# A change to a kernel

A Trainium2 kernel in Tile. Each change is traced through the code before it is run; then its result is given, and at the end why.

## The inputs

From the reference program:

~~~python
D_MODEL = 2048
BATCH = 1
SEQ = 1024
DEPTH = 1
ATT_HEADS = 8
ATT_QK_DIM = 64
ATT_V_DIM = 2 * ATT_QK_DIM
D_ATT = ATT_HEADS * ATT_V_DIM
D_ATT_QK = ATT_HEADS * 2 * ATT_QK_DIM
Q_BLOCK = 128
D_SSM = D_MODEL // 2
SSM_GROUP = 16
SSM_GROUPS = D_SSM // SSM_GROUP
SSM_STATE = 64
DT_MIN = 1e-3
DT_MAX = 1e-1
IN_SIZES = (D_ATT_QK, D_ATT_QK, D_ATT, D_ATT, D_SSM, D_SSM, D_MODEL, D_MODEL)
N_IN = sum(IN_SIZES)
RMS_EPS = 1e-6
kernel_name = "hybrid_diffattn_s5_gated_block"
_drawn_inputs = setup_inputs
def setup_inputs(seed: int = 0) -> dict:
    key = jax.random.key(seed)
    ks = jax.random.split(key, 24)
    f32 = jnp.float32
    L = DEPTH
    def nrm(k, shape, std):
        return jax.random.normal(k, shape, f32) * std
    n_idx = jnp.arange(SSM_STATE, dtype=f32)
    lam_re = -0.5 + nrm(ks[10], (L, SSM_GROUPS, SSM_STATE), 0.01)
    lam_im = math.pi * n_idx[None, None, :] + nrm(ks[11], (L, SSM_GROUPS, SSM_STATE), 0.01)
    log_dt = jax.random.uniform(ks[12], (L, SSM_GROUPS), f32,
                                minval=math.log(DT_MIN), maxval=math.log(DT_MAX))
    return {
        "x": jax.random.normal(ks[0], (BATCH, SEQ, D_MODEL), f32),
        "ln_gain": 1.0 + nrm(ks[1], (L, D_MODEL), 0.02),
        "w_in": nrm(ks[2], (L, D_MODEL, N_IN), D_MODEL ** -0.5),
        "q_norm_gain": 1.0 + nrm(ks[3], (L, ATT_QK_DIM), 0.02),
        "k_norm_gain": 1.0 + nrm(ks[4], (L, ATT_QK_DIM), 0.02),
        "lambda_q1": nrm(ks[5], (L, ATT_QK_DIM), 0.1),
        "lambda_k1": nrm(ks[6], (L, ATT_QK_DIM), 0.1),
        "lambda_q2": nrm(ks[7], (L, ATT_QK_DIM), 0.1),
        "lambda_k2": nrm(ks[8], (L, ATT_QK_DIM), 0.1),
        "subln_gain": 1.0 + nrm(ks[9], (L, ATT_V_DIM), 0.02),
        "ssm_lambda_re": lam_re,
        "ssm_lambda_im": lam_im,
        "ssm_log_dt": log_dt,
        "ssm_b_re": nrm(ks[13], (L, SSM_GROUPS, SSM_STATE, SSM_GROUP), (2.0 * SSM_GROUP) ** -0.5),
        "ssm_b_im": nrm(ks[14], (L, SSM_GROUPS, SSM_STATE, SSM_GROUP), (2.0 * SSM_GROUP) ** -0.5),
        "ssm_c_re": nrm(ks[15], (L, SSM_GROUPS, SSM_GROUP, SSM_STATE), (2.0 * SSM_STATE) ** -0.5),
        "ssm_c_im": nrm(ks[16], (L, SSM_GROUPS, SSM_GROUP, SSM_STATE), (2.0 * SSM_STATE) ** -0.5),
        "ssm_d": 1.0 + nrm(ks[17], (L, D_SSM), 0.1),
        "w_glu": nrm(ks[18], (L, D_SSM, D_SSM), D_SSM ** -0.5),
        "b_glu": nrm(ks[19], (L, D_SSM), 0.01),
        "w_proj_att": nrm(ks[20], (L, D_ATT, D_MODEL), D_ATT ** -0.5),
        "w_proj_ssm": nrm(ks[21], (L, D_SSM, D_MODEL), D_SSM ** -0.5),
        "w_out": nrm(ks[22], (L, D_MODEL, D_MODEL), D_MODEL ** -0.5),
    }
def setup_inputs(seed=0):
    import zlib
    import numpy as np
    out = dict(_drawn_inputs(seed))
    spreads = {}
    factors = {'ln_gain': 4.846,
     'q_norm_gain': 8.0,
     'k_norm_gain': 8.0,
     'lambda_q1': 200.0,
     'lambda_q2': 3.864,
     'lambda_k2': 5.941,
     'subln_gain': 38.651,
     'ssm_lambda_re': 64.0,
     'ssm_lambda_im': 61.696,
     'ssm_log_dt': 62.12,
     'ssm_b_re': 64.0,
     'ssm_b_im': 64.0,
     'ssm_c_re': 64.0,
     'ssm_c_im': 64.0,
     'ssm_d': 4.386,
     'b_glu': 186.821}
    for name, (base, spread) in spreads.items():
        noise = np.random.default_rng([zlib.crc32(name.encode()), seed]).standard_normal(out[name].shape)
        drawn = base * np.exp(spread * noise) if base else spread * noise
        out[name] = __import__('jax').numpy.asarray(drawn.astype(out[name].dtype))
    for name, factor in factors.items():
        out[name] = (out[name] * factor).astype(out[name].dtype)
    return out
~~~

## The kernel

This version passes the check below. Parts that the changes do not touch are left out, as marked.

~~~python
import math
from contextlib import ExitStack
import concourse.bass as bass
import concourse.tile as tile
from concourse import mybir
from concourse._compat import with_exitstack
from concourse.masks import make_identity
F32 = mybir.dt.float32
F32R = mybir.dt.float32r
I32 = mybir.dt.int32
AF = mybir.ActivationFunctionType
ALU = mybir.AluOpType
AX = mybir.AxisListType
PSUM = bass.MemoryType.PSUM
DRAM = bass.MemoryType.DRAM
P = 128
S = 1024
DM = 2048
H = 8
KT = DM // P
NT = S // P
G = 64
CH = 16
NST = 64
TC = 8
NPAIR = G // 2
NP = 1
WT = 512
EPS = 1e-6
LAM_INIT = 0.8 - 0.6 * math.exp(-0.3 * 0)
NEG = -1.0e30
C_LNG = 0
C_GQ = C_LNG + KT
C_GK = C_GQ + 1
C_SUB = C_GK + 1
C_BGLU = C_SUB + 1
C_LRE = C_BGLU + 8
C_LIM = C_LRE + NPAIR
C_LDT = C_LIM + NPAIR
C_D = C_LDT + NPAIR
N_SMALL = C_D + NPAIR
@with_exitstack
def hybrid_block(ctx: ExitStack, tc: tile.TileContext, x_t, x_n, w_t, w_v, w_glu, w_pa, w_ps,
                 w_out, small, lams, ssm_bc, out, dbg=None):
    nc = tc.nc
    V, A, Q, T, D = nc.vector, nc.scalar, nc.gpsimd, nc.tensor, nc.sync
    const = ctx.enter_context(tc.tile_pool(name="const", bufs=1))
    dram = ctx.enter_context(tc.tile_pool(name="dram", bufs=1, space=DRAM))
    wpool = ctx.enter_context(tc.tile_pool(name="wpool", bufs=3))
    def split(hi, lo, src, eng=None):
        A.activation(hi, src, AF.Copy)
        (eng or V).tensor_tensor(lo, src, hi.bitcast(F32), ALU.subtract)
    def load_w(src, n):
        raw = wpool.tile([P, n, WT // n], F32, name="w_raw", tag="w_raw")
        D.dma_start(raw, src)
        hi = wpool.tile([P, n, WT // n], F32R, name="w_hi", tag="w_hi")
        lo = wpool.tile([P, n, WT // n], F32R, name="w_lo", tag="w_lo")
        split(hi, lo, raw)
        return hi, lo
    def newton_rsqrt(pool, y, v, n):
        s = pool.tile(list(v.shape), F32, name=n + "_s", tag=n + "_s")
        A.activation(s, v, AF.Sqrt)
        V.reciprocal(y, s)
        V.tensor_tensor(s, y, y, ALU.mult)
        V.tensor_tensor(s, s, v, ALU.mult)
        V.tensor_scalar(s, s, -0.5, 1.5, ALU.mult, ALU.add)
        V.tensor_tensor(y, y, s, ALU.mult)
    def exact_exp(pool, out_, x, n):
        sh = list(x.shape)
        xc = pool.tile(sh, F32, name=n + "xc")
        kf = pool.tile(sh, F32, name=n + "kf")
        r = pool.tile(sh, F32, name=n + "r")
        p = pool.tile(sh, F32, name=n + "p")
        ki = pool.tile(sh, I32, name=n + "ki")
# ... lines 75 to 90 left out
    def exact_sincos(pool, sn, cs, th, n):
        sh = list(th.shape)
        def new(m):
            return pool.tile(sh, F32, name=n + m)
# ... lines 95 to 134 left out
        V.tensor_tensor(cs, cs, z, ALU.mult)
    def cmul(eng, ore, oim, are, aim, bre, bim, t1, t2):
        eng.tensor_tensor(t1, are, bre, ALU.mult)
        eng.tensor_tensor(t2, aim, bim, ALU.mult)
        eng.tensor_tensor(ore, t1, t2, ALU.subtract)
        eng.tensor_tensor(t1, are, bim, ALU.mult)
        eng.tensor_tensor(t2, aim, bre, ALU.mult)
        eng.tensor_tensor(oim, t1, t2, ALU.add)
    sm = const.tile([P, N_SMALL], F32, name="sm")
    ident = const.tile([P, P], F32, name="ident")
    idr = const.tile([P, P], F32R, name="idr")
    maskr = const.tile([P, P], F32R, name="maskr")
    ones2 = const.tile([P, 2], F32, name="ones2")
    blk2 = const.tile([P, 2], F32, name="blk2")
    gqk = const.tile([P, 1], F32, name="gqk")
    sub8 = const.tile([P, 1], F32, name="sub8")
    nlam = const.tile([P, 1], F32, name="nlam")
    rstd = const.tile([P, NT], F32, name="rstd")
    qkss = const.tile([P, 32, NT], F32, name="qkss")
    d_q = dram.tile([H, P, S], F32, name="d_q")
    d_k = dram.tile([H, P, S], F32, name="d_k")
    d_v = dram.tile([S, 1024], F32, name="d_v")
    d_za = dram.tile([H, P, S], F32, name="d_za")
    d_zs = dram.tile([8, P, S], F32, name="d_zs")
    d_ga = dram.tile([KT, P, S], F32, name="d_ga")
    d_gs = dram.tile([KT, P, S], F32, name="d_gs")
    d_yg = dram.tile([8, P, S], F32, name="d_yg")
    d_ys = dram.tile([8, P, S], F32, name="d_ys")
    d_ps = dram.tile([KT, P, S], F32, name="d_ps")
    d_o = dram.tile([H, P, S], F32, name="d_o")
    d_row = dram.tile([1, S], F32, name="d_row")
    d_rk = dram.tile([16, S], F32, name="d_rk")
    d_f = dram.tile([H, S], F32, name="d_f")
    d_kz = dram.tile([NPAIR, 32, 256], F32, name="d_kz")
# ... lines 169 to 174 left out
    with tc.tile_pool(name="mk", bufs=1) as mk:
        maskt = mk.tile([P, P], F32, name="maskt")
        V.memset(maskt, 0.0)
        Q.affine_select(out=maskt, in_=maskt, compare_op=ALU.is_ge, fill=NEG, base=0,
                        pattern=[[-1, P]], channel_multiplier=1)
# ... lines 180 to 184 left out
    def act_half(pool, loader):
        ah = [pool.tile([P, 512], F32R, name="ah", tag=f"ah{k}") for k in range(8)]
        al = [pool.tile([P, 512], F32R, name="al", tag=f"al{k}") for k in range(8)]
        for k in range(8):
            loader(k, ah[k], al[k])
        return ah, al
    def proj_half(src, a, ps):
        ah, al = a
        for k in range(8):
            if k % 4 == 0:
                wh, wl = load_w(src[:, k:k + 4], 4)
            for n, (w, b) in enumerate(((wh, ah), (wh, al), (wl, ah))):
                T.matmul(ps, lhsT=w[:, k % 4], rhs=b[k], start=(k == 0 and n == 0), stop=(k == 7 and n == 2))
        return ps
    def glu_half(t, act, psum, tag, ev):
        tk = slice(t * 512, (t + 1) * 512)
        def ld(k, hi, lo):
            r = ev.tile([P, 512], F32, name="r", tag="r")
            D.dma_start(r, d_yg[k, :, tk])
            split(hi, lo, r)
        a = act_half(act, ld)
        for ct in range(8):
            ps = proj_half(w_glu[ct], a, psum.tile([P, 512], F32, name="pg", tag=tag))
            sg = ev.tile([P, 512], F32, name="sg", tag="sg")
            A.activation(sg, ps, AF.Sigmoid, bias=sm[:, C_BGLU + ct:C_BGLU + ct + 1])
            r = ev.tile([P, 512], F32, name="r", tag="r")
            D.dma_start(r, d_yg[ct, :, tk])
            z = ev.tile([P, 512], F32, name="z", tag="z")
            D.dma_start(z, d_zs[ct, :, tk])
            Q.tensor_tensor(r, r, sg, ALU.mult)
            Q.tensor_tensor(r, r, z, ALU.mult)
            D.dma_start(d_ys[ct, :, tk], r)
    with ExitStack() as pa_ctx:
        hpool = pa_ctx.enter_context(tc.tile_pool(name="hpool", bufs=1))
        hh = [hpool.tile([P, S], F32R, name=f"hh{k}") for k in range(KT)]
        hl = [hpool.tile([P, S], F32R, name=f"hl{k}") for k in range(KT)]
        rbc = hpool.tile([P, S], F32, name="rbc")
        ssm_ctx = ExitStack()
        par = ssm_ctx.enter_context(tc.tile_pool(name="par", bufs=1, side="right"))
        acc = pa_ctx.enter_context(tc.tile_pool(name="acc", bufs=4, space=PSUM))
        sps = pa_ctx.enter_context(tc.tile_pool(name="sps", bufs=1, space=PSUM))
        first = load_w(w_t[8, :, 0:4], 4)
        pw = par.tile([P, 2, NPAIR, 9], F32, name="pw")
        coef = par.tile([P, 2, NPAIR], F32, name="coef")
        r8 = par.tile([P, NPAIR], F32, name="r8")
        elo = par.tile([P, 2, NPAIR, 16], F32, name="elo")
        ehi = par.tile([P, 2, NPAIR, 8], F32, name="ehi")
        idc = par.tile([32, CH], F32, name="idc")
        bd = par.tile([P, NP, 2, 32], F32, name="bd")
        cbh = par.tile([P, NP, 2, 256], F32R, name="cbh")
        cbl = par.tile([P, NP, 2, 256], F32R, name="cbl")
        sst = par.tile([P, 2, NP, P], F32, name="sst")
        with tc.tile_pool(name="pro", bufs=1) as pro:
            for k in range(KT):
                xr = pro.tile([P, S], F32, name="xr", tag="xr", bufs=2)
                D.dma_start(xr, x_t[:, k])
                g = sm[:, C_LNG + k:C_LNG + k + 1]
                A.activation(hh[k], xr, AF.Copy, scale=g)
                V.scalar_tensor_tensor(hl[k], xr, g, hh[k].bitcast(F32), ALU.mult, ALU.subtract)
            s2 = pro.tile([P, 2, NT], F32, name="s2")
            ss = pro.tile([P, NT], F32, name="ss")
            for t in range(NT):
                for i in range(2):
                    xn = pro.tile([P, S], F32, name="xn", tag="xn", bufs=2)
                    D.dma_start(xn, x_n[t * P:(t + 1) * P, i * S:(i + 1) * S])
                    A.activation(xn, xn, AF.Square, accum_out=s2[:, i, t:t + 1])
            V.tensor_tensor(ss, s2[:, 0], s2[:, 1], ALU.add)
            V.tensor_scalar(ss, ss, 1.0 / DM, EPS, ALU.mult, ALU.add)
            newton_rsqrt(pro, rstd, ss, "rs")
            rt = sps.tile([NT, P], F32, name="rt", tag="tr", bufs=2)
            T.transpose(rt, rstd, ident)
            rts = pro.tile([NT, P], F32, name="rts")
            V.tensor_copy(rts, rt)
            D.dma_start(d_row.rearrange("o (t p) -> (o t) p", p=P), rts)
            D.dma_start(rbc, d_row.to_broadcast([P, S]))
            lm = pro.tile([P, 4, 64], F32, name="lm")
            D.dma_start(lm, lams.to_broadcast([P, 4, 64]))
            lp = pro.tile([P, 2, 64], F32, name="lp")
            V.tensor_tensor(lp, lm[:, 0:2], lm[:, 2:4], ALU.mult)
            ls = pro.tile([P, 2], F32, name="ls")
            V.tensor_reduce(ls, lp, AX.X, ALU.add)
            le = pro.tile([P, 2], F32, name="le")
            exact_exp(pro, le, ls, "le")
            V.tensor_tensor(nlam, le[:, 1:2], le[:, 0:1], ALU.subtract)
            V.tensor_scalar(nlam, nlam, LAM_INIT, None, ALU.subtract)
            def new(n):
                return pro.tile([P, NPAIR], F32, name=n)
# ... lines 272 to 284 left out
            pt1 = pro.tile([P, NPAIR, 8], F32, name="pt1")
            pt2 = pro.tile([P, NPAIR, 8], F32, name="pt2")
# ... lines 287 to 336 left out
            zz = pro.tile([P, 1, P], F32, name="zz")
            V.memset(zz, 0.0)
            D.dma_start(d_kz.rearrange("a b c -> (a b) c")[:, 0:P].rearrange("(p r) c -> p r c", p=P),
                        zz.to_broadcast([P, 8, P]))
        stg = pa_ctx.enter_context(tc.tile_pool(name="stg", bufs=2))
        sp = ssm_ctx.enter_context(tc.tile_pool(name="sp", bufs=1, side="right"))
        def proj_t(src, pre=None):
            ps = [acc.tile([P, 512], F32, name="acc", tag="acc") for _ in range(2)]
            for k4 in range(0, KT, 4):
                wh, wl = pre if pre is not None and k4 == 0 else load_w(src[:, k4:k4 + 4], 4)
                for j in range(4):
                    k = k4 + j
                    for n, (w, a) in enumerate(((wh, hh), (wh, hl), (wl, hh))):
                        for t in range(2):
                            T.matmul(ps[t], lhsT=w[:, j], rhs=a[k][:, t * 512:(t + 1) * 512],
                                     start=(k == 0 and n == 0), stop=(k == KT - 1 and n == 2))
            return ps
        def ssm_tile(ct, ut):
            unat = sp.tile([P, 8, TC, CH], F32, name="unat", tag="b1")
            utv = ut.rearrange("p (c j) -> p j c", j=TC)
            for b in range(2):
                tp = sps.tile([P, 4, P], F32, name="tp", tag="tr", bufs=2)
# ... lines 359 to 362 left out
            ynat = sp.tile([P, TC, 8, CH], F32, name="ynat", tag="b2")
            for q in range(4):
                ssm_unit(ct, q, unat, ynat)
            yt = sp.tile([P, P, TC], F32, name="yt", tag="b1")
            for b in range(2):
                tp = sps.tile([P, 4, P], F32, name="tp", tag="tr", bufs=2)
# ... lines 369 to 372 left out
        def ssm_unit(ct, q, unat, ynat):
            p0 = ct * 4 + q
            pr = slice(p0, p0 + NP)
            tp = sps.tile([P, 2, P], F32, name="tp", tag="tr", bufs=2)
            for g in range(2):
                T.transpose(tp[:, g], unat[:, 2 * q + g].rearrange("p j c -> p (j c)"), ident)
            uh = sp.tile([P, 2, P], F32R, name="uh")
            ul = sp.tile([P, 2, P], F32R, name="ul")
            split(uh, ul, tp)
            bc = sp.tile([P, NP, 4, CH], F32, name="bc")
            D.dma_start(bc, ssm_bc[:, pr])
            bb = sp.tile([P, 2, NP, CH], F32, name="bb")
            s1 = sp.tile([P, NP, 9, CH], F32, name="s1")
            s2 = sp.tile([P, NP, 9, CH], F32, name="s2")
            cf = [coef[:, i, pr].unsqueeze(2).to_broadcast([P, NP, CH]) for i in range(2)]
            cmul(Q, bb[:, 0], bb[:, 1], bc[:, :, 0], bc[:, :, 1], cf[0], cf[1], s1[:, :, 0], s2[:, :, 0])
            bp = sp.tile([P, 2, NP, TC, CH], F32, name="bp", tag="bp")
# ... lines 390 to 392 left out
            ca = sp.tile([P, 2, NP, 9, CH], F32, name="ca")
# ... lines 394 to 410 left out
            tp = sps.tile([P, NP, 2, 2, 64], F32, name="tp", tag="tr", bufs=2)
# ... lines 412 to 414 left out
            bh = sp.tile([P, 2, P], F32R, name="bh")
            bl = sp.tile([P, 2, P], F32R, name="bl")
            tpf = tp.rearrange("p r g i n -> p (r g) (i n)")
            split(bh, bl, tpf)
            gp = sps.tile([32, NP, P], F32, name="gp", tag="v")
            for r in range(NP):
# ... lines 421 to 423 left out
            gs = sp.tile([32, NP, P], F32, name="gs")
            V.tensor_copy(gs, gp)
            for r in range(NP):
                V.scalar_tensor_tensor(gs[:, r, 0:CH], idc, sm[0:32, C_D + p0 + r:C_D + p0 + r + 1],
                                       gs[:, r, 0:CH], ALU.mult, ALU.add)
            D.dma_start(d_kz[pr, :, P:2 * P].rearrange("r c n -> c r n"), gs)
            kr = sp.tile([P, 2, P], F32, name="kr", tag="bp")
            for g in range(2):
# ... lines 432 to 434 left out
            kh = sp.tile([P, 2, P], F32R, name="kh")
            kl = sp.tile([P, 2, P], F32R, name="kl")
            split(kh, kl, kr, Q)
            vp = sps.tile([P, NP, 2, P], F32, name="vp", tag="v")
# ... lines 439 to 443 left out
            vs = sp.tile([P, 2, NP, P], F32, name="vs")
# ... lines 445 to 452 left out
            ex = sp.tile([P, 2, NP, 8, 16], F32, name="ex")
            eh = [ehi[:, i, pr].unsqueeze(3).to_broadcast([P, NP, 8, 16]) for i in range(2)]
            el = [elo[:, i, pr].unsqueeze(2).to_broadcast([P, NP, 8, 16]) for i in range(2)]
            e1 = sp.tile([P, NP, 8, 16], F32, name="e1", tag="s1")
            e2 = sp.tile([P, NP, 8, 16], F32, name="e2", tag="s2")
# ... lines 458 to 460 left out
            f1 = sp.tile([P, NP, P], F32, name="f1")
            f2 = sp.tile([P, NP, P], F32, name="f2")
            ro = sp.tile([P, 2, NP, P], F32, name="ro")
            V.tensor_tensor(f1, vs[:, 0], er, ALU.mult)
            V.tensor_tensor(f2, vs[:, 1], ei, ALU.mult)
            V.tensor_tensor(ro[:, 0], f1, f2, ALU.add)
            V.tensor_tensor(f1, vs[:, 1], er, ALU.mult)
            V.tensor_tensor(f2, vs[:, 0], ei, ALU.mult)
            V.tensor_tensor(ro[:, 1], f1, f2, ALU.subtract)
# ... lines 470 to 480 left out
            sh = sp.tile([P, 2, NP, P], F32R, name="sh")
            sl = sp.tile([P, 2, NP, P], F32R, name="sl")
            split(sh, sl, sst, Q)
            yp = sps.tile([P, NP, 256], F32, name="yp", tag="y")
# ... lines 485 to 495 left out
            w1 = sp.tile([P, 256], F32, name="w1", tag="ro")
            A.activation(w1, ypf, AF.Square)
            V.tensor_scalar(w1, w1, 0.044715, 1.0, ALU.mult, ALU.add)
            V.tensor_tensor(w1, w1, ypf, ALU.mult)
            A.activation(w1, w1, AF.Sigmoid, scale=2.0 * math.sqrt(2.0 / math.pi))
            V.tensor_tensor(ynat[:, :, 2 * q:2 * q + 2, :].rearrange("p j g c -> p g j c"),
                            w1.rearrange("p (g j c) -> p g j c", g=2, c=CH),
                            yp.rearrange("p r (g j c) -> p (r g) j c", g=2, c=CH), ALU.mult)
        def evac_qk(ps, dst, col):
            for t in range(2):
                st = stg.tile([P, 512], F32, name="st", tag="st", bufs=3)
                A.activation(st, ps[t], AF.Copy)
                D.dma_start(dst[:, t * 512:(t + 1) * 512], st)
                sq = stg.tile([P, 512], F32, name="sq", tag="sq")
                A.activation(sq, ps[t], AF.Square)
                sp_ = sps.tile([P, 4, 2], F32, name="ssp", tag="tr", bufs=2)
                for j in range(4):
                    T.matmul(sp_[:, j], lhsT=sq[:, j * P:(j + 1) * P], rhs=blk2, start=True, stop=True)
                V.tensor_copy(qkss[:, col:col + 2, 4 * t:4 * t + 4], sp_.rearrange("p j c -> p c j"))
        def evac_gate(ps, dst, silu):
            for t in range(2):
                st = stg.tile([P, 512], F32, name="st", tag="st", bufs=3)
                sg = stg.tile([P, 512], F32, name="sg", tag="sq")
                V.tensor_tensor(st, ps[t], rbc[:, t * 512:(t + 1) * 512], ALU.mult)
                A.activation(sg, st, AF.Sigmoid)
                if silu:
                    Q.tensor_tensor(st, st, sg, ALU.mult)
                    D.dma_start(dst[:, t * 512:(t + 1) * 512], st)
                else:
                    D.dma_start(dst[:, t * 512:(t + 1) * 512], sg)
        def do_u(ct):
            ps = proj_t(w_t[ct], None)
            ut = sp.tile([P, S], F32, name="ut", tag="b2")
            for t in range(2):
                V.tensor_tensor(ut[:, t * 512:(t + 1) * 512], ps[t], rbc[:, t * 512:(t + 1) * 512], ALU.mult)
            return ut
        rest = []
        for i in range(8):
            rest += [("q", i), ("k", i), ("za", i), ("zs", i), ("ga", 2 * i), ("ga", 2 * i + 1),
                     ("gs", 2 * i), ("gs", 2 * i + 1)]
        def do_rest(todo, pre=None):
            for kind, i in todo:
                if kind == "q":
                    evac_qk(proj_t(w_t[8 + i], pre), d_q[i], 2 * i)
                    pre = None
                elif kind == "k":
                    evac_qk(proj_t(w_t[16 + i]), d_k[i], 16 + 2 * i)
                elif kind == "za":
                    evac_gate(proj_t(w_t[24 + i]), d_za[i], True)
                elif kind == "zs":
                    evac_gate(proj_t(w_t[32 + i]), d_zs[i], True)
                elif kind == "ga":
                    evac_gate(proj_t(w_t[40 + i]), d_ga[i], False)
                else:
                    evac_gate(proj_t(w_t[56 + i]), d_gs[i], False)
        do_rest([("q", 0), ("k", 0), ("q", 1)], first)
        rest = [r for r in rest if r not in (("q", 0), ("k", 0), ("q", 1))]
        per = 5
        for ct in range(8):
            ut = do_u(ct)
            ssm_tile(ct, ut)
            do_rest(rest[:per])
            rest = rest[per:]
        ssm_ctx.close()
        act = ctx.enter_context(tc.tile_pool(name="act", bufs=1, side="right"))
        do_rest(rest)
        for cb in range(2):
            for th in range(2):
                ps = [acc.tile([P, 512], F32, name="acc", tag="acc") for _ in range(4)]
                for k in range(KT):
                    wh, wl = load_w(w_v[cb, :, k:k + 1], 1)
                    for t in range(4):
                        tt = slice((4 * th + t) * P, (4 * th + t + 1) * P)
                        for n, (a, w) in enumerate(((hh, wh), (hh, wl), (hl, wh))):
                            T.matmul(ps[t], lhsT=a[k][:, tt], rhs=w[:, 0],
                                     start=(k == 0 and n == 0), stop=(k == KT - 1 and n == 2))
                for t in range(4):
                    tt = 4 * th + t
                    st = stg.tile([P, 512], F32, name="st", tag="st", bufs=3)
                    A.activation(st, ps[t], AF.Copy, scale=rstd[:, tt:tt + 1])
                    D.dma_start(d_v[tt * P:(tt + 1) * P, cb * 512:(cb + 1) * 512], st)
        rq = const.tile([P, 32, NT], F32, name="rq")
        r2 = stg.tile([P, 1, NT], F32, name="r2")
        V.tensor_tensor(r2[:, 0], rstd, rstd, ALU.mult)
        V.tensor_scalar(qkss, qkss, 1.0 / 64, None, ALU.mult)
        V.tensor_tensor(qkss, qkss, r2.to_broadcast([P, 32, NT]), ALU.mult)
        V.tensor_scalar(qkss, qkss, EPS, None, ALU.add)
        newton_rsqrt(stg, rq, qkss, "rq")
        r3 = stg.tile([P, 1, NT], F32, name="r3")
        V.tensor_copy(r3[:, 0], rstd)
        V.tensor_tensor(rq, rq, r3.to_broadcast([P, 32, NT]), ALU.mult)
        rkp = sps.tile([P, P], F32, name="rkp", tag="tr", bufs=2)
        T.transpose(rkp, rq[:, 16:32].rearrange("p a t -> p (a t)"), ident)
        rks = stg.tile([P, P], F32, name="rks")
        V.tensor_copy(rks, rkp)
        D.dma_start(d_rk.rearrange("a (t p) -> (a t) p", p=P), rks)
        nrq = const.tile([P, 16, NT], F32, name="nrq")
        V.tensor_scalar(nrq, rq[:, 0:16], -1.0, None, ALU.mult)
        with tc.tile_pool(name="eva", bufs=1, side="right") as eva:
            glu_half(0, act, acc, "acc", eva)
    sums = const.tile([P, H, NT, 2], F32, name="sums")
    ssq = const.tile([P, H, NT], F32, name="ssq")
    ev = ctx.enter_context(tc.tile_pool(name="ev", bufs=2, side="right"))
    with ExitStack() as at:
        kq = at.enter_context(tc.tile_pool(name="kq", bufs=1))
        pp = at.enter_context(tc.tile_pool(name="pp", bufs=2))
        tiny = at.enter_context(tc.tile_pool(name="tiny", bufs=6))
        ssp = at.enter_context(tc.tile_pool(name="ssp", bufs=2, space=PSUM))
        tps = at.enter_context(tc.tile_pool(name="tps", bufs=1, space=PSUM))
        ac2 = at.enter_context(tc.tile_pool(name="ac2", bufs=1, space=PSUM))
        def head(h):
            qs, kh, kl = [], [], []
            for c in range(2):
                qd = kq.tile([P, S], F32, name="qd", tag="qd")
                for e in range(2):
                    D.dma_start(qd[64 * e:64 * e + 64], d_q[h, 64 * c:64 * c + 64])
                q_ = kq.tile([P, S], F32R, name="qs", tag=f"qs{c}", bufs=2)
                A.activation(q_, qd, AF.Copy, scale=gqk)
                V.scalar_tensor_tensor(q_[64:128], qd[64:128], gqk[64:128], q_[64:128].bitcast(F32),
                                       ALU.mult, ALU.subtract)
                kd = kq.tile([P, S], F32, name="kd", tag="kd")
                for e in range(2):
                    D.dma_start(kd[64 * e:64 * e + 64], d_k[h, 64 * c:64 * c + 64])
                rk = kq.tile([P, S], F32, name="rk", tag="rk")
                D.dma_start(rk, d_rk[2 * h + c:2 * h + c + 1].to_broadcast([P, S]))
                Q.tensor_tensor(kd, kd, rk, ALU.mult)
                k1 = kq.tile([P, S], F32R, name="kh", tag=f"kh{c}", bufs=2)
                k2 = kq.tile([P, S], F32R, name="kl", tag=f"kl{c}", bufs=2)
                split(k1, k2, kd)
                qs.append(q_)
                kh.append(k1)
                kl.append(k2)
            vd = kq.tile([P, NT, P], F32, name="vd", tag="vd")
            D.dma_start(vd, d_v[:, h * P:(h + 1) * P].rearrange("(t p) c -> p t c", p=P))
            vh = kq.tile([P, NT, P], F32R, name="vh", tag="vh", bufs=2)
            vl = kq.tile([P, NT, P], F32R, name="vl", tag="vl", bufs=2)
            split(vh, vl, vd)
            for qb in range(2):
                nk = 4 * qb + 4
                wth = pp.tile([P, 8, 512], F32R, name="wth", tag="wth", bufs=1)
                wtl = pp.tile([P, 8, 512], F32R, name="wtl", tag="wtl", bufs=1)
                for t in range(4):
                    tt = 4 * qb + t
                    w = (tt + 1) * P
                    pc = []
                    for c in range(2):
                        sps_ = ssp.tile([P, S], F32, name="s", tag="s")
# ... lines 643 to 650 left out
                        mx = tiny.tile([P, 1], F32, name="mx", tag="mx")
                        V.tensor_reduce(mx, sps_[:, 0:w], AX.X, ALU.max)
                        V.tensor_tensor(mx, mx, nrq[:, 2 * h + c, tt:tt + 1], ALU.mult)
                        pe = pp.tile([P, S], F32, name="pe", tag=f"pe{c}")
                        if c == 0:
                            su = tiny.tile([P, 2], F32, name="su", tag="su")
# ... lines 657 to 661 left out
                    rr = tiny.tile([P, 1], F32, name="rr", tag="rr")
                    V.scalar_tensor_tensor(rr, rs[:, 1:2], su[:, 0:1], nlam, ALU.mult, ALU.mult)
                    V.scalar_tensor_tensor(pc[0][:, 0:w], pc[1][:, 0:w], rr, pc[0][:, 0:w], ALU.mult, ALU.add)
                    for j0 in range(0, tt + 1, 4):
                        n = min(4, tt + 1 - j0)
                        tp = tps.tile([P, 4, P], F32, name="tp", tag="tp", bufs=2)
# ... lines 668 to 671 left out
                op = tps.tile([P, 512], F32, name="op", tag="op")
# ... lines 673 to 678 left out
                os_ = pp.tile([P, 512], F32, name="os", tag="os")
                A.activation(os_, op, AF.Copy)
                D.dma_start(d_o[h, :, qb * 512:(qb + 1) * 512], os_)
                sq = pp.tile([P, 512], F32, name="osq", tag="osq")
                A.activation(sq, op, AF.Square)
                sm_ = tps.tile([P, 4, 2], F32, name="osm", tag="tp", bufs=2)
# ... lines 685 to 689 left out
        fr = tiny.tile([P, H, NT], F32, name="fr", tag="fr", bufs=1)
# ... lines 691 to 696 left out
        fp = tps.tile([64, P], F32, name="fp", tag="tp", bufs=2)
        T.transpose(fp, fr.rearrange("p h t -> p (h t)"), ident)
        fs = tiny.tile([64, P], F32, name="fs", tag="fs", bufs=1)
# ... lines 700 to 702 left out
        for t in range(2):
            tk = slice(t * 512, (t + 1) * 512)
            def ld(k, hi, lo):
                r = ev.tile([P, 512], F32, name="r", tag="r")
                D.dma_start(r, d_ys[k, :, tk])
                split(hi, lo, r)
            a = act_half(act, ld)
            for ct in range(KT):
                ps = proj_half(w_ps[ct], a, ac2.tile([P, 512], F32, name="pc", tag="pc"))
                z = ev.tile([P, 512], F32, name="z", tag="z")
# ... lines 713 to 715 left out
    mg = ctx.enter_context(tc.tile_pool(name="mg", bufs=1))
    po = ctx.enter_context(tc.tile_pool(name="po", bufs=6, space=PSUM))
    ac3 = ctx.enter_context(tc.tile_pool(name="ac3", bufs=2, space=PSUM))
    halves = []
    for t in range(2):
        tk = slice(t * 512, (t + 1) * 512)
        def ld(k, hi, lo):
            r = ev.tile([P, 512], F32, name="r", tag="r")
            D.dma_start(r, d_o[k, :, tk])
            f = ev.tile([P, 512], F32, name="f", tag="sg")
            D.dma_start(f, d_f[k:k + 1, tk].to_broadcast([P, 512]))
            z = ev.tile([P, 512], F32, name="z", tag="z")
            D.dma_start(z, d_za[k, :, tk])
            V.scalar_tensor_tensor(r, r, sub8, f, ALU.mult, ALU.mult)
            V.tensor_tensor(r, r, z, ALU.mult)
            split(hi, lo, r)
        halves.append(act_half(mg if t == 0 else act, ld))
    for t in range(2):
        tk = slice(t * 512, (t + 1) * 512)
        mh, ml = [], []
        for ct in range(KT):
            ps = proj_half(w_pa[ct], halves[t], ac3.tile([P, 512], F32, name="pc", tag="pc"))
            z = ev.tile([P, 512], F32, name="z", tag="z")
            D.dma_start(z, d_ga[ct, :, tk])
            r = ev.tile([P, 512], F32, name="r", tag="r")
# ... lines 741 to 743 left out
            mh.append(mg.tile([P, 512], F32R, name="mh", tag=f"mh{ct}"))
            ml.append(mg.tile([P, 512], F32R, name="ml", tag=f"ml{ct}"))
            split(mh[ct], ml[ct], r)
        for cb in range(4):
            ps = [po.tile([P, 512], F32, name="o", tag="o") for _ in range(4)]
# ... lines 749 to 755 left out
            for i in range(4):
                tt = slice((4 * t + i) * P, (4 * t + i + 1) * P)
                r = ev.tile([P, 512], F32, name="r", tag="r")
# ... lines 759 to 761 left out
    if dbg is not None:
        loc = locals()
        for k, ap in dbg.items():
            D.dma_start(ap, loc[k])
def layout(np, inputs):
    f = {k: np.asarray(v) for k, v in inputs.items()}
    def rep(a):
        return np.concatenate([a, a], axis=0)
    x = f["x"][0]
# ... lines 771 to 774 left out
    cols = np.concatenate([w[:, 4096:5120], w[:, 0:1024], w[:, 1024:2048], w[:, 3072:4096],
                           w[:, 5120:6144], w[:, 6144:8192], w[:, 8192:10240]], axis=1)
    def tiles(m):
        k, n = m.shape
        return m.reshape(k // P, P, n // P, P).transpose(2, 1, 0, 3)
    def wide(m):
        k, n = m.shape
        return m.reshape(k // P, P, n // 512, 512).transpose(2, 1, 0, 3)
    d["w_t"] = tiles(cols)
# ... lines 784 to 787 left out
    d["w_out"] = wide(f["w_out"][0])
    def pairs(a):
        a = a.reshape((NPAIR, 2, NST) + a.shape[2:])
        a = np.moveaxis(a, 0, 2)
        return a.reshape((P,) + a.shape[2:])
# ... lines 793 to 805 left out
_INS = ["x_t", "x_n", "w_t", "w_v", "w_glu", "w_pa", "w_ps", "w_out", "small", "lams", "ssm_bc"]
def kernel(**inputs):
# ... lines 808 to 813 left out
    for name in _INS:
        a = _np.ascontiguousarray(laid[name])
        arrays[f"in_{name}_dram"] = a
        args.append(nc.dram_tensor(f"in_{name}_dram", a.shape, mybir.dt.from_np(a.dtype), kind="ExternalInput").ap())
    args.append(nc.dram_tensor("out_0_dram", (S, DM), F32, kind="ExternalOutput").ap())
# ... lines 819 to 823 left out
~~~

## The check

Each version is built for the chip and then run in the instruction-level simulator with its race detector on. The run must end, and the outputs must be finite and agree with the reference within bounds. A version can fail by a data race, a semaphore race, a deadlock, NaN or inf, wrong values, a read of memory that it has not written, or a refusal by the build. The simulator fills memory that was never written with NaN and refuses most reads of bytes that still belong to an earlier tile. Tile gives a tile its slot at its first write; tiles of one tag take their slots in the order in which the code first writes them, while other ready work may be reordered; a deadlock over slots is found when the kernel is built.

## Change 1, to the kernel above

~~~diff
--- before.py
+++ after.py
@@ -151,9 +151,10 @@
     nlam = const.tile([P, 1], F32, name="nlam")
     rstd = const.tile([P, NT], F32, name="rstd")
     qkss = const.tile([P, 32, NT], F32, name="qkss")
-    d_q = dram.tile([H, P, S], F32, name="d_q")
     d_k = dram.tile([H, P, S], F32, name="d_k")
-    d_v = dram.tile([S, 1024], F32, name="d_v")
+    d_qs = [dram.tile([H, P, S], F32, name=f"d_q{i}") for i in range(2)]
+    d_ks = [dram.tile([H, P, S], F32, name=f"d_k{i}") for i in range(2)]
+    d_vs = [dram.tile([S, 1024], F32, name=f"d_v{i}") for i in range(2)]
     d_za = dram.tile([H, P, S], F32, name="d_za")
     d_zs = dram.tile([8, P, S], F32, name="d_zs")
     d_ga = dram.tile([KT, P, S], F32, name="d_ga")
@@ -235,20 +236,18 @@
         cbl = par.tile([P, NP, 2, 256], F32R, name="cbl")
         sst = par.tile([P, 2, NP, P], F32, name="sst")
         with tc.tile_pool(name="pro", bufs=1) as pro:
+            ssp = sps.tile([P, KT, NT, 2], F32, name="ssp", tag="tr", bufs=2)
             for k in range(KT):
-                xr = pro.tile([P, S], F32, name="xr", tag="xr", bufs=2)
+                xr = pro.tile([P, S], F32, name="xr", tag="xr", bufs=3)
                 D.dma_start(xr, x_t[:, k])
                 g = sm[:, C_LNG + k:C_LNG + k + 1]
                 A.activation(hh[k], xr, AF.Copy, scale=g)
                 V.scalar_tensor_tensor(hl[k], xr, g, hh[k].bitcast(F32), ALU.mult, ALU.subtract)
-            s2 = pro.tile([P, 2, NT], F32, name="s2")
+                A.activation(xr, xr, AF.Square)
+                for t in range(NT):
+                    T.matmul(ssp[:, k, t], lhsT=xr[:, t * P:(t + 1) * P], rhs=ones2, start=True, stop=True)
             ss = pro.tile([P, NT], F32, name="ss")
-            for t in range(NT):
-                for i in range(2):
-                    xn = pro.tile([P, S], F32, name="xn", tag="xn", bufs=2)
-                    D.dma_start(xn, x_n[t * P:(t + 1) * P, i * S:(i + 1) * S])
-                    A.activation(xn, xn, AF.Square, accum_out=s2[:, i, t:t + 1])
-            V.tensor_tensor(ss, s2[:, 0], s2[:, 1], ALU.add)
+            V.tensor_reduce(ss, ssp[:, :, :, 0].rearrange("p k t -> p t k"), AX.X, ALU.add)
             V.tensor_scalar(ss, ss, 1.0 / DM, EPS, ALU.mult, ALU.add)
             newton_rsqrt(pro, rstd, ss, "rs")
             rt = sps.tile([NT, P], F32, name="rt", tag="tr", bufs=2)
@@ -257,6 +256,11 @@
             V.tensor_copy(rts, rt)
             D.dma_start(d_row.rearrange("o (t p) -> (o t) p", p=P), rts)
             D.dma_start(rbc, d_row.to_broadcast([P, S]))
+        stg = pa_ctx.enter_context(tc.tile_pool(name="stg", bufs=2))
+        def params():
+            with tc.tile_pool(name="pro2", bufs=1, side="right") as pro:
+                params_(pro)
+        def params_(pro):
             lm = pro.tile([P, 4, 64], F32, name="lm")
             D.dma_start(lm, lams.to_broadcast([P, 4, 64]))
             lp = pro.tile([P, 2, 64], F32, name="lp")
@@ -338,8 +342,6 @@
             V.memset(zz, 0.0)
             D.dma_start(d_kz.rearrange("a b c -> (a b) c")[:, 0:P].rearrange("(p r) c -> p r c", p=P),
                         zz.to_broadcast([P, 8, P]))
-        stg = pa_ctx.enter_context(tc.tile_pool(name="stg", bufs=2))
-        sp = ssm_ctx.enter_context(tc.tile_pool(name="sp", bufs=1, side="right"))
         def proj_t(src, pre=None):
             ps = [acc.tile([P, 512], F32, name="acc", tag="acc") for _ in range(2)]
             for k4 in range(0, KT, 4):
@@ -501,20 +503,66 @@
             V.tensor_tensor(ynat[:, :, 2 * q:2 * q + 2, :].rearrange("p j g c -> p g j c"),
                             w1.rearrange("p (g j c) -> p g j c", g=2, c=CH),
                             yp.rearrange("p r (g j c) -> p (r g) j c", g=2, c=CH), ALU.mult)
-        def evac_qk(ps, dst, col):
+        rq = const.tile([P, 32, NT], F32, name="rq")
+        nrq = const.tile([P, 16, NT], F32, name="nrq")
+        def qk_norms():
+            r2 = stg.tile([P, 1, NT], F32, name="r2")
+            V.tensor_tensor(r2[:, 0], rstd, rstd, ALU.mult)
+            V.tensor_scalar(qkss, qkss, 1.0 / 64, None, ALU.mult)
+            V.tensor_tensor(qkss, qkss, r2.to_broadcast([P, 32, NT]), ALU.mult)
+            V.tensor_scalar(qkss, qkss, EPS, None, ALU.add)
+            newton_rsqrt(stg, rq, qkss, "rq")
+            r3 = stg.tile([P, 1, NT], F32, name="r3")
+            V.tensor_copy(r3[:, 0], rstd)
+            V.tensor_tensor(rq, rq, r3.to_broadcast([P, 32, NT]), ALU.mult)
+            rkp = sps.tile([P, P], F32, name="rkp", tag="tr", bufs=2)
+            T.transpose(rkp, rq[:, 16:32].rearrange("p a t -> p (a t)"), ident)
+            rks = stg.tile([P, P], F32, name="rks")
+            V.tensor_copy(rks, rkp)
+            D.dma_start(d_rk.rearrange("a (t p) -> (a t) p", p=P), rks)
+            V.tensor_scalar(nrq, rq[:, 0:16], -1.0, None, ALU.mult)
+        def norms(src, col, t):
+            sq = stg.tile([P, 512], F32, name="sq", tag="sq")
+            A.activation(sq, src, AF.Square)
+            sp_ = sps.tile([P, 4, 2], F32, name="ssq_", tag="tr", bufs=2)
+            for j in range(4):
+                T.matmul(sp_[:, j], lhsT=sq[:, j * P:(j + 1) * P], rhs=blk2, start=True, stop=True)
+            V.tensor_copy(qkss[:, col:col + 2, 4 * t:4 * t + 4], sp_.rearrange("p j c -> p c j"))
+        def store2(dst, hi, lo):
+            for d_, s_ in zip(dst, (hi, lo)):
+                D.dma_start(d_, s_.bitcast(F32))
+        def split_tiles():
+            return (stg.tile([P, 512], F32R, name="sh_", tag="sh_"),
+                    stg.tile([P, 512], F32R, name="sl_", tag="sl_", bufs=1))
+        def evac_q(ps, h):
             for t in range(2):
-                st = stg.tile([P, 512], F32, name="st", tag="st", bufs=3)
+                tk = slice(t * 512, (t + 1) * 512)
+                hi, lo = split_tiles()
+                A.activation(hi, ps[t], AF.Copy, scale=gqk)
+                V.scalar_tensor_tensor(lo, ps[t], gqk, hi.bitcast(F32), ALU.mult, ALU.subtract)
+                store2([d[h, :, tk] for d in d_qs], hi, lo)
+                norms(ps[t], 2 * h, t)
+        def evac_k(ps, h):
+            for t in range(2):
+                st = stg.tile([P, 512], F32, name="st", tag="st")
                 A.activation(st, ps[t], AF.Copy)
-                D.dma_start(dst[:, t * 512:(t + 1) * 512], st)
-                sq = stg.tile([P, 512], F32, name="sq", tag="sq")
-                A.activation(sq, ps[t], AF.Square)
-                sp_ = sps.tile([P, 4, 2], F32, name="ssp", tag="tr", bufs=2)
-                for j in range(4):
-                    T.matmul(sp_[:, j], lhsT=sq[:, j * P:(j + 1) * P], rhs=blk2, start=True, stop=True)
-                V.tensor_copy(qkss[:, col:col + 2, 4 * t:4 * t + 4], sp_.rearrange("p j c -> p c j"))
+                D.dma_start(d_k[h, :, t * 512:(t + 1) * 512], st)
+                norms(ps[t], 16 + 2 * h, t)
+        def norm_k(h):
+            for t in range(2):
+                tk = slice(t * 512, (t + 1) * 512)
+                st = stg.tile([P, 512], F32, name="st", tag="st")
+                D.dma_start(st, d_k[h, :, tk])
+                rb = stg.tile([P, 512], F32, name="rb", tag="sq")
+                for c in range(2):
+                    D.dma_start(rb[64 * c:64 * c + 64], d_rk[2 * h + c:2 * h + c + 1, tk].to_broadcast([64, 512]))
+                V.tensor_tensor(st, st, rb, ALU.mult)
+                hi, lo = split_tiles()
+                split(hi, lo, st)
+                store2([d[h, :, tk] for d in d_ks], hi, lo)
         def evac_gate(ps, dst, silu):
             for t in range(2):
-                st = stg.tile([P, 512], F32, name="st", tag="st", bufs=3)
+                st = stg.tile([P, 512], F32, name="st", tag="st")
                 sg = stg.tile([P, 512], F32, name="sg", tag="sq")
                 V.tensor_tensor(st, ps[t], rbc[:, t * 512:(t + 1) * 512], ALU.mult)
                 A.activation(sg, st, AF.Sigmoid)
@@ -531,15 +579,22 @@
             return ut
         rest = []
         for i in range(8):
-            rest += [("q", i), ("k", i), ("za", i), ("zs", i), ("ga", 2 * i), ("ga", 2 * i + 1),
+            rest += [("q", i), ("k", i)]
+        rest += [("nk", 0)]
+        for i in range(8):
+            rest += [("za", i), ("zs", i), ("ga", 2 * i), ("ga", 2 * i + 1),
                      ("gs", 2 * i), ("gs", 2 * i + 1)]
         def do_rest(todo, pre=None):
             for kind, i in todo:
                 if kind == "q":
-                    evac_qk(proj_t(w_t[8 + i], pre), d_q[i], 2 * i)
+                    evac_q(proj_t(w_t[8 + i], pre), i)
                     pre = None
                 elif kind == "k":
-                    evac_qk(proj_t(w_t[16 + i]), d_k[i], 16 + 2 * i)
+                    evac_k(proj_t(w_t[16 + i]), i)
+                elif kind == "nk":
+                    qk_norms()
+                    for h in range(H):
+                        norm_k(h)
                 elif kind == "za":
                     evac_gate(proj_t(w_t[24 + i]), d_za[i], True)
                 elif kind == "zs":
@@ -548,8 +603,10 @@
                     evac_gate(proj_t(w_t[40 + i]), d_ga[i], False)
                 else:
                     evac_gate(proj_t(w_t[56 + i]), d_gs[i], False)
-        do_rest([("q", 0), ("k", 0), ("q", 1)], first)
-        rest = [r for r in rest if r not in (("q", 0), ("k", 0), ("q", 1))]
+        do_rest(rest[:3], first)
+        params()
+        sp = ssm_ctx.enter_context(tc.tile_pool(name="sp", bufs=1, side="right"))
+        rest = rest[3:]
         per = 5
         for ct in range(8):
             ut = do_u(ct)
@@ -571,33 +628,17 @@
                                      start=(k == 0 and n == 0), stop=(k == KT - 1 and n == 2))
                 for t in range(4):
                     tt = 4 * th + t
-                    st = stg.tile([P, 512], F32, name="st", tag="st", bufs=3)
-                    A.activation(st, ps[t], AF.Copy, scale=rstd[:, tt:tt + 1])
-                    D.dma_start(d_v[tt * P:(tt + 1) * P, cb * 512:(cb + 1) * 512], st)
-        rq = const.tile([P, 32, NT], F32, name="rq")
-        r2 = stg.tile([P, 1, NT], F32, name="r2")
-        V.tensor_tensor(r2[:, 0], rstd, rstd, ALU.mult)
-        V.tensor_scalar(qkss, qkss, 1.0 / 64, None, ALU.mult)
-        V.tensor_tensor(qkss, qkss, r2.to_broadcast([P, 32, NT]), ALU.mult)
-        V.tensor_scalar(qkss, qkss, EPS, None, ALU.add)
-        newton_rsqrt(stg, rq, qkss, "rq")
-        r3 = stg.tile([P, 1, NT], F32, name="r3")
-        V.tensor_copy(r3[:, 0], rstd)
-        V.tensor_tensor(rq, rq, r3.to_broadcast([P, 32, NT]), ALU.mult)
-        rkp = sps.tile([P, P], F32, name="rkp", tag="tr", bufs=2)
-        T.transpose(rkp, rq[:, 16:32].rearrange("p a t -> p (a t)"), ident)
-        rks = stg.tile([P, P], F32, name="rks")
-        V.tensor_copy(rks, rkp)
-        D.dma_start(d_rk.rearrange("a (t p) -> (a t) p", p=P), rks)
-        nrq = const.tile([P, 16, NT], F32, name="nrq")
-        V.tensor_scalar(nrq, rq[:, 0:16], -1.0, None, ALU.mult)
+                    hi, lo = split_tiles()
+                    A.activation(hi, ps[t], AF.Copy, scale=rstd[:, tt:tt + 1])
+                    V.scalar_tensor_tensor(lo, ps[t], rstd[:, tt:tt + 1], hi.bitcast(F32), ALU.mult, ALU.subtract)
+                    store2([d[tt * P:(tt + 1) * P, cb * 512:(cb + 1) * 512] for d in d_vs], hi, lo)
         with tc.tile_pool(name="eva", bufs=1, side="right") as eva:
             glu_half(0, act, acc, "acc", eva)
     sums = const.tile([P, H, NT, 2], F32, name="sums")
     ssq = const.tile([P, H, NT], F32, name="ssq")
     ev = ctx.enter_context(tc.tile_pool(name="ev", bufs=2, side="right"))
     with ExitStack() as at:
-        kq = at.enter_context(tc.tile_pool(name="kq", bufs=1))
+        kq = at.enter_context(tc.tile_pool(name="kq", bufs=2))
         pp = at.enter_context(tc.tile_pool(name="pp", bufs=2))
         tiny = at.enter_context(tc.tile_pool(name="tiny", bufs=6))
         ssp = at.enter_context(tc.tile_pool(name="ssp", bufs=2, space=PSUM))
@@ -606,34 +647,22 @@
         def head(h):
             qs, kh, kl = [], [], []
             for c in range(2):
-                qd = kq.tile([P, S], F32, name="qd", tag="qd")
+                rows = slice(64 * c, 64 * c + 64)
+                q_, k1, k2 = (kq.tile([P, S], F32R, name=n, tag=f"{n}{c}") for n in ("qs", "kh", "kl"))
                 for e in range(2):
-                    D.dma_start(qd[64 * e:64 * e + 64], d_q[h, 64 * c:64 * c + 64])
-                q_ = kq.tile([P, S], F32R, name="qs", tag=f"qs{c}", bufs=2)
-                A.activation(q_, qd, AF.Copy, scale=gqk)
-                V.scalar_tensor_tensor(q_[64:128], qd[64:128], gqk[64:128], q_[64:128].bitcast(F32),
-                                       ALU.mult, ALU.subtract)
-                kd = kq.tile([P, S], F32, name="kd", tag="kd")
-                for e in range(2):
-                    D.dma_start(kd[64 * e:64 * e + 64], d_k[h, 64 * c:64 * c + 64])
-                rk = kq.tile([P, S], F32, name="rk", tag="rk")
-                D.dma_start(rk, d_rk[2 * h + c:2 * h + c + 1].to_broadcast([P, S]))
-                Q.tensor_tensor(kd, kd, rk, ALU.mult)
-                k1 = kq.tile([P, S], F32R, name="kh", tag=f"kh{c}", bufs=2)
-                k2 = kq.tile([P, S], F32R, name="kl", tag=f"kl{c}", bufs=2)
-                split(k1, k2, kd)
+                    D.dma_start(q_[64 * e:64 * e + 64].bitcast(F32), d_qs[e][h, rows])
+                    D.dma_start(k1[64 * e:64 * e + 64].bitcast(F32), d_ks[0][h, rows])
+                    D.dma_start(k2[64 * e:64 * e + 64].bitcast(F32), d_ks[1][h, rows])
                 qs.append(q_)
                 kh.append(k1)
                 kl.append(k2)
-            vd = kq.tile([P, NT, P], F32, name="vd", tag="vd")
-            D.dma_start(vd, d_v[:, h * P:(h + 1) * P].rearrange("(t p) c -> p t c", p=P))
-            vh = kq.tile([P, NT, P], F32R, name="vh", tag="vh", bufs=2)
-            vl = kq.tile([P, NT, P], F32R, name="vl", tag="vl", bufs=2)
-            split(vh, vl, vd)
+            vh, vl = (kq.tile([P, NT, P], F32R, name=n, tag=n) for n in ("vh", "vl"))
+            for v_, d_ in zip((vh, vl), d_vs):
+                D.dma_start(v_.bitcast(F32), d_[:, h * P:(h + 1) * P].rearrange("(t p) c -> p t c", p=P))
             for qb in range(2):
                 nk = 4 * qb + 4
-                wth = pp.tile([P, 8, 512], F32R, name="wth", tag="wth", bufs=1)
-                wtl = pp.tile([P, 8, 512], F32R, name="wtl", tag="wtl", bufs=1)
+                wth = pp.tile([P, nk, 512], F32R, name="wth", tag=f"wth{qb}", bufs=1)
+                wtl = pp.tile([P, nk, 512], F32R, name="wtl", tag=f"wtl{qb}", bufs=1)
                 for t in range(4):
                     tt = 4 * qb + t
                     w = (tt + 1) * P
~~~

### Trace

1. The diff, in order.
 - DRAM: `d_q` and `d_v` go; `d_qs`, `d_ks`, `d_vs` come as hi/lo pairs; `d_k` stays.
 - Prologue: `xr` gets 3 bufs; squares of `xr` go through TensorE into PSUM tile `ssp` (tag `tr`); the `x_n` loop goes.
 - `stg` opens earlier. Parameter work moves into `params_`, in a right-side pool `pro2`. `sp` opens after it.
 - The norm code moves into `qk_norms`; `rq` and `nrq` are now allocated just before it.
 - `evac_qk` becomes `evac_q`, `evac_k`, `norm_k`; new `stg` tags `sh_` (2 bufs), `sl_` (1); `st` drops from 3 bufs to 2.
 - `rest` is reordered, with one `("nk", 0)`.
 - The V loop splits before storing.
 - `kq` has 2 bufs; `head` loads ready-split operands; `wth`/`wtl` get a tag per `qb`.

2. RMS sum. `ssp` is 16*8*2*4 = 1024 bytes, within one 2 KiB bank. Matmul (k=0,t=0) writes two columns, (7,3) another two, (15,7) the last two. Each has `start=True`. The Trainium skill's PSUM page says that `first_mm` clears bits over the bank and leaves data; no column is added to twice, so no sum is lost. `ssp[p,k,t]` holds token t*128+p summed over 128 features; the reduce over k gives all 2048. VectorE has one PSUM input there. This agrees with the removed `s2` sum.

3. Is `xr` squared too early? `A.activation(xr, xr, AF.Square)` comes after `hh` (ScalarE) and `hl` (VectorE) read it; Tile tracks the write after those reads, and the next DMA into the slot against the matmuls. `ones2`'s initialisation lies in lines not printed.

4. Moved scope. `params_` is called after q0, k0, q1, before `sp` opens; `pro2` closes first, so right-side pools nest. `sp` is looked up when `do_u` and `ssm_unit` run, after its assignment. `first` is still consumed by q0. Lines 272 to 284 and 287 to 336 are left out; their names and bytes cannot be judged.

5. Order of `rest`. 16 q/k entries, one nk, 48 gates: 65. Three are taken first, 62 remain, and 13 q/k entries precede nk. With `per = 5`, trip ct=2 takes indices 10 to 14 and meets nk at 13. By then columns 0..15 (q) and 16..31 (k) of `qkss` are all written. Eight trips take 40; the last 22 run before `glu_half`, so `d_zs[7]` is stored before it is loaded.

6. Are q and k still the same numbers? `evac_q` computes hi = ps*gqk and lo = ps*gqk - hi, with one PSUM and one SBUF tensor. Row 64c+d uses `gqk` at that row; the old head also relied on both halves carrying the same gain. `d_qs[0]` fills rows 0..63 and `d_qs[1]` rows 64..127, the former hi/lo layout. `norm_k` multiplies rows 64c..64c+63 by `d_rk[2h+c]`, the row made from `rq` column 16+2h+c. For h=0, c=0 this is row 0; for h=7, c=1 row 15. Head reads `d_ks[0]` and `d_ks[1]` after all eight are stored. Values hold.

7. V and dtype. `lo` from `ps[t]*rstd - hi` matches the old split. Stores and loads view both sides as F32, so no DMA cast is asked of the sync queue. Whether the builder objects to F32R operands filled through a bitcast is not shown and carries no weight.

8. Slots. `sl_` with one buffer: `lo` is written, DMAed, then written again for the next t. The store needs nothing later, so no cycle. In `head`, `wth0` and `wth1` hold nk = 4 and 8 blocks, matching the causal range.

9. Attention space. Old `kq` was 20 tiles of 4 KiB, 80 KiB; new is 8 tags * 2 * 4 KiB = 64 KiB. Old `wth`/`wtl` were 32 KiB; new are 2*(8+16) = 48 KiB. Net change is zero.

10. Does the larger `stg` fit beside `hpool`? Bytes per partition:
 - `const`: 640 (sm, padded) + 1536 + six small tiles 192 + qkss 1024 + rq 1024 + nrq 512 + sums 512 + ssq 256 = 5696.
 - `wpool`: 3*3*2048 = 18432.
 - `hpool`: 33*4096 = 135168.
 - `stg` before: st 6144, sq 4096, rq_s 2048, rks 1024, r2 and r3 128: 13440. After: st 4096, sq 4096, sh_ 4096, sl_ 2048, and the same 3200: 17536.

11. At `glu_half(0, ...)` with `eva` open: `act` is 16*2048 = 32768, `eva` is r, sg, z at one buffer = 6144. Before: 5696+18432+135168+13440+32768+6144 = 211648. After: 215744. The SBUF page gives 224 KiB less 16 KiB of scratch, about 208 KiB = 212992. The passing version fits with 1344 to spare; the new one is over by 2752.

12. Could lazy accounting rescue it? Leave out `sums` and `ssq` (768), first used later, and count one slot instead of two for r2, r3, rq_s and rks (1600): 215744 - 2368 = 213376, still 384 over. Everything else is in a pool that is still open: `hh`/`hl`, 16 `act` tags, the weight ring, `st`, `sq`, `sh_`, `sl_`.

13. Check in the SSM phase. `par` = 2304+256+128+4096+2048+64+256+2048+2048+1024 = 14272. Printed `sp` tags: b1, b2 8192; uh, ul 2048; bc, bb 384; s1, s2 1152; bp 1024; ca 1152; bh, bl 2048; gs 512; kh, kl 2048; vs, ex 2048; f1, f2 1024; ro 1024; sh, sl 2048: 24704. Before: 5696+18432+135168+13440+14272+24704 = 211712, which fits. After: 215808, over by 2816, and hidden tiles can only add. Two independent phases land about 2.8 KB over.

14. Weighing. The data flow, order, PSUM use and slot rotation close. The remaining fault is space: `stg` grew by 4096 bytes where about 1.3 KB was free, with `hpool` still open. The trimmed `st` and `sl_` counts soften it but do not pay for `sh_`. It would be met at build, before any run. The doubt is the exact usable limit: the page says approximately 208 KiB, and the lines in `kernel` that create the builder object are left out and might change the scratch. The forecast is a refusal by the build for lack of SBUF space.

Verdict before the run: the build refuses it (chance of passing: 37 in 100).

### Result

The version was refused by the build.

~~~text
ValueError: Not enough space for pool "sp" with 24.125 kb per partition, max_allocated=0 in MemoryType.SB. There was 21.21875 kb per partition left
  Pool allocated at kernel.py:608
  line 849, in kernel: hybrid_block(tc, *args)
~~~

## Trying a fix

Step 13 found this: `sp` asks 24.125 KiB, exactly its 24704 bytes, with 21.21875 KiB left, so 2976 bytes are missing beside the enlarged `stg`. Single-buffering `sh_` returns 2048 bytes; moving `rks` into tag `st` returns its two 512-byte slots, 3072 in all.

~~~diff
--- before.py
+++ after.py
@@ -518,5 +518,5 @@
             rkp = sps.tile([P, P], F32, name="rkp", tag="tr", bufs=2)
             T.transpose(rkp, rq[:, 16:32].rearrange("p a t -> p (a t)"), ident)
-            rks = stg.tile([P, P], F32, name="rks")
+            rks = stg.tile([P, P], F32, name="rks", tag="st")
             V.tensor_copy(rks, rkp)
             D.dma_start(d_rk.rearrange("a (t p) -> (a t) p", p=P), rks)
@@ -533,5 +533,5 @@
                 D.dma_start(d_, s_.bitcast(F32))
         def split_tiles():
-            return (stg.tile([P, 512], F32R, name="sh_", tag="sh_"),
+            return (stg.tile([P, 512], F32R, name="sh_", tag="sh_", bufs=1),
                     stg.tile([P, 512], F32R, name="sl_", tag="sl_", bufs=1))
         def evac_q(ps, h):
~~~

The space left for `sp` becomes 24800 bytes against 24704. After `par` and `sp` close, 39072 bytes hold the 38912 of `act` and `eva`. Each reused slot waits only for its own split and store or its own row store, so no slot cycle arises. Margins are thin but counted from the message. The remaining risks are names or sizes in the left-out parameter lines and acceptance of F32R operands loaded through F32 views. Chance of passing: 77 in 100.

The patched version passed the check.

The run confirms that the 3072 bytes returned place `sp`; the patched version was not run on a chip. The patch cures the fault for the check and gives up the second `sh_` buffer's overlap. "Each reused slot waits only for" is wrong: the slot of `rks` first waits for the last use of an earlier `st` tile. Neither hunk was tested alone. One buffer in place of two for the `rq_s` scratch (1024 bytes) and two in place of three for `w_raw` (2048 bytes) would also return 3072 bytes; that was not run.

## Why change 1 failed

The rule that decides is that a pool is placed with all its slots at once, and a pool larger than the space left is refused at build; the message shows this. Before the change `stg` was 4096 bytes smaller: `st` had three buffers, and the tags `sh_` and `sl_` did not exist. That kept `sp` within the space left while `hpool`, `wpool` and `par` stayed open.

On a chip. The build refuses this version, so no program exists and nothing reaches a chip.

The trace in hindsight. Step 13 decided it. Its "over by 2816" is against the rounded limit of 212992; the message puts the shortage 160 bytes higher, and those bytes are either used outside the printed sum or missing from that limit. Step 14's "about 1.3 KB was free" is too high for the same reason: in the SSM phase the message gives 21728 + 4096 - 24704 = 1120 bytes.

Step 10's count of `stg` holds, and it is the one that the SSM phase needed.

The result settles the doubt over the usable limit in step 14. The passing run settles what step 7 left open for this kernel: the check accepts the F32R operands that `head` fills by DMA from `d_qs`, `d_ks` and `d_vs` through F32 views. Step 11's second overflow, in the `eva` phase, was not reported in the failing version; the patched version frees 3072 bytes there too, more than the 2752 claimed. Steps 3, 4 and 13 left unprinted lines open, and the patched version passes with those lines as they are.

To carry over. When a change adds tags to a pool that stays open beside others, multiply each new tag by its buffers, subtract what was trimmed, and add up every pool live when the next one opens.
